# A change to a kernel

A Trainium2 kernel in raw Bass. Each change is traced through the code before it is run; then its result is given, and at the end why.

## The inputs

From the reference program:

~~~python
D_MODEL = 1024
BATCH = 1
SEQ = 256
DEPTH = 2
CHUNK = 64
Q_BLOCK = 128
ROPE_THETA = 10000.0
EPS = 1e-6
A_HEADS = 4
A_HEAD_DIM = 64
A_V_DIM = 2 * A_HEAD_DIM
B_HEADS = 8
B_KV_HEADS = 2
B_HEAD_DIM = 64
WINDOW = 128
WINDOW_CHUNKS = WINDOW // CHUNK
A_Q = A_HEADS * 2 * A_HEAD_DIM
A_K = A_HEADS * 2 * A_HEAD_DIM
A_V = A_HEADS * A_V_DIM
B_Q = B_HEADS * B_HEAD_DIM
B_K = B_KV_HEADS * B_HEAD_DIM
B_V = B_KV_HEADS * B_HEAD_DIM
L0_IN = A_Q + A_K + A_V + B_Q + B_K + B_V
L0_OUT = A_V + B_Q
L0_SPLIT = (A_Q, A_Q + A_K, A_Q + A_K + A_V, A_Q + A_K + A_V + B_Q,
            A_Q + A_K + A_V + B_Q + B_K)
C_HEADS = 16
C_Q_RANK = 256
C_KV_RANK = 128
C_NOPE = 64
C_ROPE = 32
C_V = 64
C_QK = C_NOPE + C_ROPE
C_IN = C_Q_RANK + C_KV_RANK + C_ROPE
C_OUT = C_HEADS * C_V
D_FF = 2816
N_EXPERTS = 8
TOP_K = 2
D_FF_EXPERT = 3584
kernel_name = "hybrid_diff_swa_mla_moe_trunk"
_drawn_inputs = setup_inputs
def setup_inputs(seed: int = 0) -> dict:
    key = jax.random.key(seed)
    ks = jax.random.split(key, 32)
    def w(k, shape, fan_in):
        return jax.random.normal(k, shape, jnp.float32) * fan_in ** -0.5
    def gain(k, n):
        return 1.0 + 0.05 * jax.random.normal(k, (n,), jnp.float32)
    return {
        "x": jax.random.normal(ks[0], (BATCH, SEQ, D_MODEL), jnp.float32),
        "l0_norm_attn": gain(ks[1], D_MODEL),
        "l0_w_in": w(ks[2], (D_MODEL, L0_IN), D_MODEL),
        "l0_a_q_norm": gain(ks[3], A_HEAD_DIM),
        "l0_a_k_norm": gain(ks[4], A_HEAD_DIM),
        "l0_a_lambda": 0.1 * jax.random.normal(ks[5], (4, A_HEAD_DIM), jnp.float32),
        "l0_a_subln": gain(ks[6], A_V_DIM),
        "l0_b_q_norm": gain(ks[7], B_HEAD_DIM),
        "l0_b_k_norm": gain(ks[8], B_HEAD_DIM),
        "l0_b_sinks": 0.5 * jax.random.normal(ks[9], (B_HEADS,), jnp.float32),
        "l0_w_out": w(ks[10], (L0_OUT, D_MODEL), L0_OUT),
        "l0_norm_ffn": gain(ks[11], D_MODEL),
        "l0_ffn_w_gu": w(ks[12], (D_MODEL, 2 * D_FF), D_MODEL),
        "l0_ffn_w_down": w(ks[13], (D_FF, D_MODEL), D_FF),
        "l1_norm_attn": gain(ks[14], D_MODEL),
        "l1_c_w_in": w(ks[15], (D_MODEL, C_IN), D_MODEL),
        "l1_c_q_lora_norm": gain(ks[16], C_Q_RANK),
        "l1_c_kv_lora_norm": gain(ks[17], C_KV_RANK),
        "l1_c_w_uq": w(ks[18], (C_Q_RANK, C_HEADS * C_QK), C_Q_RANK),
        "l1_c_w_ukv": w(ks[19], (C_KV_RANK, C_HEADS * (C_NOPE + C_V)), C_KV_RANK),
        "l1_c_q_norm": gain(ks[20], C_QK),
        "l1_c_k_norm": gain(ks[21], C_QK),
        "l1_c_w_out": w(ks[22], (C_OUT, D_MODEL), C_OUT),
        "l1_norm_ffn": gain(ks[23], D_MODEL),
        "l1_router": w(ks[24], (D_MODEL, N_EXPERTS), D_MODEL),
        "l1_exp_w_gu": w(ks[25], (N_EXPERTS, D_MODEL, 2 * D_FF_EXPERT), D_MODEL),
        "l1_exp_w_down": w(ks[26], (N_EXPERTS, D_FF_EXPERT, D_MODEL), D_FF_EXPERT),
    }
def setup_inputs(seed=0):
    import zlib
    import numpy as np
    out = dict(_drawn_inputs(seed))
    spreads = {}
    factors = {'l0_b_q_norm': 4.691,
     'l0_b_k_norm': 4.711,
     'l0_b_sinks': 8.0,
     'l1_c_q_lora_norm': 3.955,
     'l1_c_kv_lora_norm': 3.08,
     'l1_c_q_norm': 8.0,
     'l1_c_k_norm': 4.146}
    for name, (base, spread) in spreads.items():
        noise = np.random.default_rng([zlib.crc32(name.encode()), seed]).standard_normal(out[name].shape)
        drawn = base * np.exp(spread * noise) if base else spread * noise
        out[name] = __import__('jax').numpy.asarray(drawn.astype(out[name].dtype))
    for name, factor in factors.items():
        out[name] = (out[name] * factor).astype(out[name].dtype)
    return out
~~~

## The kernel

This version passes the check below. Parts that the changes do not touch are left out, as marked.

~~~python
import math
import numpy as np
import concourse.bass as bass
from concourse import mybir
from contextlib import ExitStack
P = 128
D = 1024
SEQ = 256
NT = SEQ // P
KC = D // P
CHUNK = 64
EPS = 1e-6
# ... lines 13 to 18 left out
C_HEADS, C_NOPE, C_ROPE, C_V = 16, 64, 32, 64
C_QK = C_NOPE + C_ROPE
# ... lines 21 to 23 left out
NE, FFE = 8, 3584
LAM_INIT = 0.8 - 0.6 * math.exp(-0.3 * 0)
NEG = -1.0e30
COLS = 512
RING = 6
# ... lines 29 to 54 left out
        for kind in ("ffn_g", "ffn_u"):
# ... lines 56 to 63 left out
GROUP = 32
SETS = 3
CHUNKS_DN = 4
def expert_order():
    order = [("gu", k, c) for k in range(2) for c in range(KC)]
    order += [("d", 0, m) for m in range(CHUNKS_DN)]
    order += [("gu", 2, c) for c in range(KC)]
    order += [("d", 1, m) for m in range(CHUNKS_DN)]
    order += [("gu", 3, c) for c in range(KC // 2)]
    order += [("d", 2, m) for m in range(CHUNKS_DN)]
    return order + [("d", 3, m) for m in range(CHUNKS_DN // 2)]
EXP = expert_order()
# ... lines 76 to 83 stand in the diff
GROUPS_AT = (3, 2, 3, 3, 2, 3, 3, 2)
RANK_AT = (4, 0, 1, 5, 2, 3, 6)
PASSES = 3
assert len(UQ) == SLOTS and NU % LOOP_HOMES == 0
assert min(GROUPS_AT[0], NG) * GROUP + (PASSES - 1) * CAP >= SEQ
assert SEQ * 2 // 5 <= 64 + (PASSES - 1) * CAP
def runs_of(quarters):
    runs = []
    for j, o in enumerate(quarters):
        if runs and runs[-1][1] + (j - runs[-1][0]) * COLS == o:
            runs[-1] = (runs[-1][0], runs[-1][1], j + 1)
        else:
            runs.append((j, o, j + 1))
    return runs
# ... lines 98 to 104 stand in the diff
GATHER_AT = {0: (1, 2), 1: (2, 4), 3: (4, 6), 5: (6, 8)}
GATHERS = {0: (0, 1)} | {i0: (i0, i1) for i0, i1 in GATHER_AT.values()}
def block_of(slot):
    b = max(b for b in range(len(BLOCK0) - 1) if BLOCK0[b] <= slot)
    return b, slot - BLOCK0[b]
def gather_banks(i0, i1):
    if i0 == 0:
        return 4, 5
    return (0, 1) if SLOT0[i1] - SLOT0[i0] <= 128 else (0, 1, 2, 7)
def gathered_through(i):
    return sum(len(gather_banks(*ij)) for i0, ij in GATHERS.items() if i0 <= i)
def gather_of(i):
    return max(i0 for i0 in GATHERS if i0 <= i)
def groups_before(p, i):
    if p == 0:
# ... lines 120 to 127 stand in the diff
        return 4 * sum(at < i for at in SCATTER_AT) + (4 if i > NE else 0)
    return 4 * len(SCATTER_AT) + 4 + 4 * (NE + 1) * (p - 1) + 4 * i
def loop_transfers(n):
    return NU // LOOP_HOMES, n // LOOP_HOMES + 1
STREAM = IN0 + OUT0 + FFN + IN1 + UKV + UQ + OUT1
# ... lines 133 to 140 left out
U0 = len(STREAM)
SLAB_HOMES = 15
RING_FIRST = 2
HOME_OF = [14] + [(U0 - RING + i) % RING for i in range(RING_FIRST)]
HOME_OF += range(SLAB_HOMES, SLAB_HOMES + LATE_HOMES)
HOME_OF += [(U0 - RING + i) % RING for i in range(RING_FIRST, RING)]
# ... lines 147 to 167 stand in the diff
    return PIECE if piece[0].startswith("ffn_d") else (piece[3] - piece[2]) * piece[4]
X_NORM0, X_MERGE0, X_NORM1 = 0, 4, 8
X_FFN = 12
X_NORM2 = X_FFN + NT * FFN_CHUNKS
X_LORA = X_NORM2 + 4
# ... lines 173 to 179 stand in the diff
def piece_halves(u):
    name, _, c0, c1, w = STREAM[u]
# ... lines 182 to 198 left out
def build(nc, A):
# ... lines 200 to 202 left out
    with ctx:
        def sb(name, shape, dt=f32):
            return ctx.enter_context(nc.sbuf_tensor(name, shape, dt))
        def sem(name):
            return ctx.enter_context(nc.semaphore(name))
        sb("slab", [P, 15 * PIECE])
        arena = sb("arena", [P, 17696])
# ... lines 210 to 248 left out
        def home(k):
            if k < SLAB_HOMES:
                return homes[:, k, :]
# ... lines 252 to 260 stand in the diff
        v1 = arena1[:, 3072:3072 + NT * 1024].rearrange("p (t n) -> p t n", t=NT)
        triu = arena1[:, 0:P]
# ... lines 263 to 270 left out
        onehot_gated = home(SLAB_HOMES + 1)[:, 0:NT * NE * CAP].rearrange("p (t e s) -> p t e s", t=NT, e=NE)
# ... lines 272 to 292 left out
        gate = arena3[:, 0:1536].rearrange("p (g n) -> p g n", g=NG)
# ... lines 294 to 309 left out
        PS = ctx.enter_context(nc.psum_tensor("PS", [P, 8, COLS], f32))
# ... lines 311 to 323 left out
        used = sem("pieces_used")
# ... lines 325 to 362 left out
        pv_done = sem("pv_done")
# ... lines 364 to 374 left out
        onehot_ready = sem("onehot_ready")
        scat_transposed = sem("scat_transposed")
        scat_ready = sem("scat_ready")
        gates_out = sem("gates_by_slot_out")
# ... lines 379 to 385 stand in the diff
        gate_ready = sem("gate_ready")
        half_silu = sem("half_silu")
# ... lines 388 to 397 left out
        order_ready = sem("order_ready")
# ... lines 399 to 406 left out
        def _(sp):
            def load(u, src, n):
                if u >= RING:
# ... lines 410 to 417 stand in the diff
                sp.dma_start(home(HOME_OF[q]), A["expert_tiles"][e, n]).then_inc(home_loaded[q], 16)
            for t in range(NT):
                sp.dma_start(x[:, t, :], A["x"][0, t * P:(t + 1) * P, :]).then_inc(x_loaded[t], 16)
            for u, piece in enumerate(STREAM):
                n = piece_floats(piece)
                load(u, A["dense_tiles"][u, :, 0:n], n)
            def first_free(m):
# ... lines 425 to 434 stand in the diff
                    sp.wait_ge(used, U0 - (U0 - 1 - (k - RING)) % SLOTS)
                else:
                    sp.wait_ge(used, U0)
            def expert_at(i):
                return sp.value_load(ids_i[0:1, i:i + 1], min_val=0, max_val=NE - 1)
            def main_pass():
                e = 0
                for i in range(NE):
                    if i:
                        if i == 1:
                            sp.wait_ge(order_ready, 1)
# ... lines 446 to 452 stand in the diff
                        fill(place(m), n, e)
            def more_pass(p):
                for i in range(NE):
                    e = expert_at(i) if i else 0
                    for n in range(NU):
                        m = i * NU + n
                        if m >= LOOP_HOMES:
                            sp.wait_ge(used, U0 + p * NE * NU + m - LOOP_HOMES + 1)
                        fill(LOOP_Q[m % LOOP_HOMES], n, e)
            def store(p):
                for q in range(4):
                    t, c = q % 2, slice(q // 2 * COLS, (q // 2 + 1) * COLS)
                    sp.wait_ge(scat_added, scatters_before(p + 1, 0) - 3 + q)
                    sp.dma_start(A["out"][0, t * P:(t + 1) * P, c], x[:, t, c]).then_inc(stored, 16)
            main_pass()
            sp.wait_ge(flag_ready, 1)
            most = sp.value_load(nmax_i[0:1, 0:1], min_val=0, max_val=SEQ)
            store(0)
            with sp.If(most > 0):
                for p in range(1, PASSES):
                    sp.wait_ge(stored, 64 * p)
                    more_pass(p)
                    store(p)
                sp.wait_ge(stored, 64 * PASSES)
            sp.wait_ge(stored, 64)
        @block.gpsimd
        def _(pool):
# ... lines 480 to 537 left out
            half = C_ROPE // 2
# ... lines 539 to 565 left out
        def _(a):
# ... lines 567 to 571 left out
            def split_piece(u, n):
                a.wait_ge(ring_loaded[u % RING], 16 * (u // RING + 1))
                if u >= SLOTS:
                    a.wait_ge(used, u - SLOTS + 1)
# ... lines 576 to 588 left out
            def after(u, task=None):
                if task is not None:
                    a.wait_ge(used, u + 1)
                    task()
                split_ahead(u)
            def split_bank(i, dst, src):
                a.wait_ge(transposed, i + 1)
                a.activation(dst, src, ACT.Copy).then_inc(hi_split, 1)
            def split_half(i, t, g, b):
                split_bank(i, hT_hi[:, 4 * g:4 * g + 4, t * P:(t + 1) * P], bank(b).rearrange("p (c n) -> p c n", c=4))
            def gained_half(t, g, b):
                a.wait_ge(transposed, X_NORM0 + 2 * g + t + 1)
                for c in range(4 * g, 4 * g + 4):
                    ins = a.activation(hT_hi[:, c, t * P:(t + 1) * P], bank(b)[:, (c % 4) * P:(c % 4 + 1) * P], ACT.Copy,
                                       scale=gains[:, c:c + 1])
# ... lines 604 to 756 left out
            for t in range(NT):
                if t == 0:
                    a.wait_ge(first_tile, F_IN1)
                else:
                    a.wait_ge(used, first(IN1) + len(IN1))
# ... lines 762 to 774 left out
            for t in range(NT):
# ... lines 776 to 778 left out
                else:
                    a.wait_ge(used, first(UKV) + 1)
                kb = k1[:, t, :].rearrange("p (s n) -> p s n", n=C_QK)
                o = R_OFF[R_LORA + t]
                for n in range(4):
                    src = bank(4 * t + n).rearrange("p (s n) -> p s n", n=C_NOPE + C_V)
                    a.activation(kb[:, 4 * n:4 * n + 4, 0:C_NOPE], src[:, :, 0:C_NOPE], ACT.Copy,
                                 scale=stat[:, o + 1:o + 2]).then_inc(k_ready, 1)
# ... lines 787 to 793 left out
            def query_copies(t):
# ... lines 795 to 797 left out
                else:
                    a.wait_ge(used, first(UQ) + len(UQ))
                o = R_OFF[R_LORA + t]
                for n in range(3):
                    a.activation(q1[t][:, n * COLS:(n + 1) * COLS], bank(4 * t + n), ACT.Copy,
                                 scale=stat[:, o:o + 1]).then_inc(q_evac, 1)
# ... lines 804 to 808 left out
            def last_values():
                vb = v1[:, 1, :].rearrange("p (s n) -> p s n", n=C_V)
                o = R_OFF[R_LORA + 1]
                for n in range(4):
                    src = bank(4 + n).rearrange("p (s n) -> p s n", n=C_NOPE + C_V)
                    ins = a.activation(vb[:, 4 * n:4 * n + 4, :], src[:, :, C_NOPE:], ACT.Copy,
                                       scale=stat[:, o + 1:o + 2])
# ... lines 816 to 841 left out
            for t in range(NT):
                o = R_OFF[R_NORM3 + t]
                a.wait_ge(rstd_ready, R_NORM3 + t + 1)
                a.activation(h[:, t, :], x[:, t, :], ACT.Copy, scale=stat[:, o:o + 1]).then_inc(h_ready, 1)
            a.wait_ge(router_step, 1)
            for t in range(NT):
                o = R_OFF[R_NORM3 + t]
                a.activation(rt[:, NE * t:NE * (t + 1)], rt[:, 16 + NE * t:16 + NE * (t + 1)], ACT.Exp,
                             scale=stat[:, o:o + 1]).then_inc(logit_exp, 1)
            def copy_tokens(i0):
                i0, i1 = GATHERS[i0]
                n, banks = SLOT0[i1] - SLOT0[i0], gather_banks(i0, i1)
                per_bank = KC // len(banks)
                xT = tokens_in[:, 0:KC * n].rearrange("p (c n) -> p c n", c=KC)
                for q, b in enumerate(banks):
                    a.wait_ge(gathered, gathered_through(i0) - len(banks) + q + 1)
                    for j in range(per_bank):
                        c = per_bank * q + j
                        a.activation(xT[:, c, :], bank(b)[:, j * n:(j + 1) * n], ACT.Copy,
                                     scale=gains[:, G_MOE + c:G_MOE + c + 1]).then_inc(xT_ready, 1)
            def copy_tokens_loop(p, i, e=None):
                xT = tokens_in[:, 0:KC * CAP].rearrange("p (c n) -> p c n", c=KC)
                for b in range(2):
                    a.wait_ge(gathered, per(gathered_through(NE) + 2 * (NE * (p - 1) + i) + b + 1, e, 2))
                    for j in range(4):
                        c = 4 * b + j
                        a.activation(xT[:, c, :], bank(b)[:, j * CAP:(j + 1) * CAP], ACT.Copy,
                                     scale=gains[:, G_MOE + c:G_MOE + c + 1]).then_inc(xT_ready, 1)
            def copy_scatters():
# ... lines 871 to 876 left out
                for t in range(NT):
                    o = 256 + P * t
                    a.activation(last_weights[t][0:64, :], bank(5)[0:64, o:o + P], ACT.Copy).then_inc(scat_ready, 1)
            def split_results(b):
                n = BLOCK0[b + 1] - BLOCK0[b]
                a.wait_ge(slot_gated, 2)
                a.activation(y_hi[0:n, :], y_blocks[b % 2][0:n, :], ACT.Copy, scale=slot_gates[0:n, b:b + 1])\
                    .then_inc(y_hi_ready, 1)
            def copy_scatters_loop(p):
                for b in range(4):
                    a.wait_ge(scat_transposed, 3 + 4 * (p - 1) + b + 1)
                    a.activation(scatT_all[0:CAP, 2 * b:2 * b + 2, :],
                                 bank(SCAT_BANKS[b])[0:CAP, :].rearrange("p (e n) -> p e n", e=2), ACT.Copy)\
# ... lines 890 to 895 stand in the diff
                    if g < ng - 1:
                        a.wait_ge(set_summed, per(sets_b + (ng - 1) * k + g + 1, e, 4 * (NG - 1)))
                    else:
                        a.wait_ge(used, per(ub + last + 1, e, NU))
                if p == 0 and i in SCATTER_AT:
                    a.wait_ge(y_ready, 2 * gb)
                    split_results(SCATTER_AT[i])
# ... lines 903 to 911 stand in the diff
                        a.wait_ge(scat_ready, SCATS + 4 * p)
                        a.activation(scatT[0:CAP, :], scatT_all[0:CAP, bass.ds(e, 1) if not isinstance(e, int) else
                                                                slice(e, e + 1), :]
# ... lines 915 to 924 stand in the diff
                elif p and not last:
                    copy_tokens_loop(p, i + 1, e)
                for g in range(ng):
                    if g < ng - 1:
                        a.wait_ge(y_summed, per(gb - NE * p - i + g + 1, e, NG - 1))
                    else:
                        a.wait_ge(used, per(ub + NU, e, NU))
                    a.activation(gate[64:P, g, :], PS[64:P, 3 + g, :], ACT.Copy).then_inc(y_odd, 1)
# ... lines 933 to 945 left out
        def _(v):
# ... lines 947 to 970 left out
            def after(u, task=None):
                if task is not None:
                    v.wait_ge(used, u + 1)
# ... lines 974 to 989 left out
            def mean_square(r, inv, cols=None):
                s = stat[:, R_OFF[r]:R_OFF[r] + R_COLS[r]]
                v.tensor_scalar(s, s, inv, EPS, ALU.mult, ALU.add).then_inc(ms_ready, 1)
# ... lines 993 to 1008 left out
            def attention(s0, kind, ahead, i0):
                def front(i):
# ... lines 1011 to 1015 left out
                    scale = q_scale[:, 1, t, 4 * j:4 * j + 4].rearrange("p (s m) -> p m s", s=2)
# ... lines 1017 to 1028 left out
                    else:
                        link(ins)
                        link(v.tensor_reduce(fields[:, 0], sc[:, :, :, 0:nk], AX.X, ALU.max))
                        v.tensor_tensor(fields[:, 1], fields[:, 0], scale, ALU.mult).then_inc(bias_ready, 1)
                def sink_of(k, j):
                    return sinks[:, k, :].rearrange("p (m s) -> p m s", m=2)[:, :, 2 * j - 4:2 * j - 2]
                def back(i):
# ... lines 1036 to 1040 left out
                    if kind == "C":
                        v.tensor_reduce(fields[:, 2], probs[:, i % 2, :, :, 0:nk].rearrange("p s m n -> p m s n"),
                                        AX.X, ALU.add).then_inc(probs_summed, 1)
# ... lines 1044 to 1049 left out
                    else:
# ... lines 1051 to 1056 left out
                        for s in range(2):
                            p0, p1 = probs[:, i % 2, s, 0, 0:nk], probs[:, i % 2, s, 1, 0:nk]
                            v.scalar_tensor_tensor(out=p0, in0=p1, scalar=sm[:, 28 + s:29 + s], in1=p0,
                                                   op0=ALU.mult, op1=ALU.add).then_inc(probs_ready, 1)
# ... lines 1061 to 1063 left out
                def final(t, g):
                    v.wait_ge(pv_done, s0 + 8 * t + 4 * g + 4)
# ... lines 1066 to 1268 left out
            half = C_ROPE // 2
            def key_sums(t):
# ... lines 1271 to 1275 left out
                v.tensor_scalar(s, s, k_rope[:, t, 64:65], 1.0 / C_QK, ALU.add, ALU.mult).then_inc(ms_ready, 1)
# ... lines 1277 to 1362 left out
            def add_scattered(n, b, e=None):
                v.wait_ge(scattered, per(n + 1, e, 4))
                xs = x[:, n % 2, n % 4 // 2 * COLS:(n % 4 // 2 + 1) * COLS]
                v.tensor_tensor(xs, xs, bank(b), ALU.add).then_inc(scat_added, 1)
            sorted_slot, sorted_gates = rt[:, 440:456], rt[:, 456:472]
            ranks, cnt, over, ids = rt[:, 472:479], rt[:, 480:488], rt[:, 488:496], rt[:, 496:504]
            def mark_slots(i0, i1, slots):
                n = GROUP * GROUPS_AT[i0]
                for t in range(NT):
                    v.tensor_tensor(packed[:, t, SLOT0[i0]:SLOT0[i1]].rearrange("p (e s) -> p e s", s=n),
                                    bc(iota[:, 0:n], 1, i1 - i0),
                                    bc(slots[:, 8 * t + i0:8 * t + i1], 2, n), ALU.is_equal)\
                        .then_inc(onehot_ready, 1)
            def gate_last_slots():
                for t in range(NT):
                    v.tensor_scalar(last_gated[:, t, :], packed[:, t, SLOT0[NE - 1]:SLOT0[NE]],
                                    sorted_gates[:, 8 * t + NE - 1:8 * t + NE], None, ALU.mult).then_inc(onehot_ready, 1)
            def gates_by_slot():
# ... lines 1381 to 1383 left out
                for r, b0, b1 in ((P, 0, last), (n, last, last + 1)):
                    by_expert = PS[0:r, 7, NE * b0:NE * b1].rearrange("p (b e) -> p b e", e=NE)
                    link(v.tensor_tensor(by_expert, by_expert, slot_of[0:r, b0:b1, :], ALU.mult))
                    v.tensor_reduce(slot_gates[0:r, b0:b1], by_expert, AX.X, ALU.add).then_inc(slot_gated, 1)
# ... lines 1388 to 1395 left out
            def mark_slots_loop(p):
                for t in range(NT):
                    v.tensor_tensor(onehot[:, t, :, :], bc(iota[:, 0:CAP], 1, NE),
                                    bc(sorted_slot[:, 8 * t:8 * t + NE], 2, CAP), ALU.is_equal)\
                        .then_inc(onehot_ready, 1)
                v.wait_ge(onehot_ready, MARKS + NT + 4 * (p - 1) + 2)
                for t in range(NT):
                    v.tensor_tensor(onehot_gated[:, t, :, :], onehot[:, t, 0:NE, :],
                                    bc(sorted_gates[:, 8 * t:8 * t + 8], 2, CAP), ALU.mult).then_inc(onehot_ready, 1)
# ... lines 1405 to 1426 left out
            v.tensor_copy(ids_i[0:1, 1:NE], ids[0:1, 1:NE]).then_inc(order_ready, 1)
# ... lines 1428 to 1436 left out
            link(v.tensor_reduce(rt[:, 52:54], gates3, AX.X, ALU.add))
            link(v.reciprocal(rt[:, 54:56], rt[:, 52:54]))
            link(v.tensor_tensor(gates3, gates3, bc(rt[:, 54:56], 2, NE), ALU.mult))
            link(v.tensor_copy(sorted_gates.rearrange("p (t e) -> p t e", t=NT)[:, :, 0:1], gates3[:, :, 0:1]))
# ... lines 1441 to 1467 stand in the diff
                def turned(k):
                    if p or i or k:
                        v.wait_ge(aT_ready, per(4 * gb + ng * k, e, 4 * NG))
# ... lines 1471 to 1502 stand in the diff
                    if 0 < g <= ng:
                        v.wait_ge(half_silu, per(hb + ng * SETS + g, e, 4 * NG))
# ... lines 1505 to 1511 stand in the diff
                        turn(SETS, g - 2, P)
                for n in range(2):
                    for g in range(ng):
                        if n == 0:
                            v.wait_ge(y_odd, per(gb + g + 1, e, NG))
                        b, o = (0, GROUP * g) if p else block_of(SLOT0[i] + GROUP * g)
                        r = GROUP * n
                        v.tensor_tensor(y_blocks[b % 2][o:o + GROUP, n * COLS:(n + 1) * COLS],
                                        gate[64 + r:64 + r + GROUP, g, :], PS[r:r + GROUP, 3 + g, :], ALU.add)\
# ... lines 1521 to 1528 left out
            with v.If(most > 0):
                for p in range(1, PASSES):
# ... lines 1531 to 1536 left out
                    else:
                        v.tensor_scalar(sorted_slot, sorted_slot, -float(CAP), None, ALU.add).then_inc(router_step, 1)
# ... lines 1539 to 1545 left out
        def _(pe):
# ... lines 1547 to 1564 left out
            def project(pieces, bank_of, ready):
                u0 = first(pieces)
                for i, (_, n, c0, c1, w) in enumerate(pieces):
# ... lines 1568 to 1570 left out
                    ins.then_inc(used, 1)
# ... lines 1572 to 1582 left out
            def attention(s0, kind, pieces, i0, between=None):
                m0, u0 = s0 // 4, first(pieces)
                def scores(i):
# ... lines 1586 to 1589 left out
                    for s in range(2):
                        p = 2 * (i % 4) + s
                        for m in range(2):
                            if kind == "AB":
                                r = slice(m * HD, (m + 1) * HD)
                                q = qkT0[r, p if p < 4 else 8 + p - 4, t * P:(t + 1) * P]
                                kk = qkT0[r, 4 + p if p < 4 else 12, 0:nk]
                            else:
                                q = qT1[0:C_QK, 2 * p + m, t * P:(t + 1) * P]
                                kk = kT1[0:C_QK, 2 * p + m, 0:nk]
# ... lines 1600 to 1616 left out
                def values(i):
# ... lines 1618 to 1621 left out
                    if i == 12:
                        pe.wait_ge(lo_split, i0 + 1)
# ... lines 1624 to 1640 left out
                    ins.then_inc(pv_done, 1)
# ... lines 1642 to 1671 left out
                pe.wait_ge(lo_split, i0 + 2)
# ... lines 1673 to 1709 left out
            def rest_of_out(pieces, i0, updated, banks):
                u0 = first(pieces)
                for i in range(2):
                    pe.wait_ge(lo_split, i0 + 3 + i)
                    piece_products(u0 + i, 1, bank(6)).then_inc(used, 1)
                piece_products(u0 + 2, 0, bank(1))
                piece_products(u0 + 2, 1, bank(7)).then_inc(used, 1)
                first_halves(updated, banks)
                piece_products(u0 + 3, 0, bank(1)).then_inc(first_tile, 1)
                piece_products(u0 + 3, 1, bank(7)).then_inc(used, 1)
# ... lines 1720 to 1730 left out
            for i, (name, k, c0, c1, w) in enumerate(FFN):
# ... lines 1732 to 1772 left out
                ins.then_inc(used, 1)
# ... lines 1774 to 1787 left out
            piece_products(u, 1, bank(5)[:, 0:C_IN]).then_inc(used, 1)
# ... lines 1789 to 1795 left out
            piece_products(u + 1, 1, bank(5)[:, 0:C_IN]).then_inc(used, 1)
            u = first(UKV)
            for t in range(NT):
# ... lines 1799 to 1809 left out
                ins.then_inc((first_tile, used)[t], 1)
            for t in range(NT):
                pe.wait_ge((v_copied, v_ready)[t], 1)
                for n in range(len(UQ)):
# ... lines 1814 to 1820 left out
                    if t:
                        ins.then_inc(used, 1)
# ... lines 1823 to 1883 left out
            def gather(i0):
                pe.wait_ge(h_ready, NT)
# ... lines 1886 to 1892 stand in the diff
                        for t in range(NT):
                            cc = per_bank * q + c
                            ins = pe.matmul(bank(b)[:, c * n:(c + 1) * n], h[:, t, cc * P:(cc + 1) * P],
                                            packed[:, t, SLOT0[i0]:SLOT0[i1]], start=t == 0, stop=t == NT - 1)
# ... lines 1897 to 1909 left out
            def scatter(weights, y, n, banks, halves=(0, 1)):
                for half in halves:
                    for t in range(NT):
                        pe.matmul(bank(banks[2 * half + t]), weights[t][0:n, :],
                                  y[0:n, half * COLS:(half + 1) * COLS], start=True, stop=True).then_inc(scattered, 1)
# ... lines 1915 to 1924 left out
            def transpose_scatters():
                pe.wait_ge(onehot_ready, MARKS + NT)
# ... lines 1927 to 1940 left out
            def transpose_scatters_loop(p):
                pe.wait_ge(onehot_ready, MARKS + NT + 4 * p)
# ... lines 1943 to 1948 left out
            def tokens_T(k, m, j, g):
                b = 2 * m + j
                return act_T[k % 2][:, g, GROUP * b:GROUP * (b + 1)]
# ... lines 1952 to 1957 stand in the diff
                    i0, i1 = GATHERS[gather_of(i)]
                    width, o = SLOT0[i1] - SLOT0[i0], SLOT0[i] - SLOT0[i0]
                xT = tokens_in[:, 0:KC * width].rearrange("p (c n) -> p c n", c=KC)
                for n, (kind, k, c) in enumerate(EXP):
                    if kind == "gu" and k == 0:
                        if p == 0 and i == 0:
                            pe.wait_ge(xT_ready, c + 1)
                        elif p == 0 and c == 0:
# ... lines 1966 to 1977 stand in the diff
                        pe.wait_ge(home_loaded[q], 16 * main_transfers(i * NU + n))
                    else:
                        q = LOOP_Q[n % LOOP_HOMES]
                        every, so_far = loop_transfers(n)
                        pe.wait_ge(home_loaded[q], per(16 * (MAIN_LANDED[q] + every * NE * (p - 1) + so_far), e, 16 * every))
                    k_home = HOME_OF[q]
# ... lines 1984 to 1990 stand in the diff
                                    before = 0 if p else min(g + 1, GROUPS_AT[i - 1]) - GROUPS_AT[i - 1]
                                else:
                                    before = None
                                if before is not None:
                                    pe.wait_ge(act_ready, per(ab + before, e, 4 * NG))
# ... lines 1996 to 2002 stand in the diff
                                ins.then_inc(set_summed, 1)
                        else:
                            if c == 0:
                                pe.wait_ge(aT_ready, per(4 * gb + ng * k + g + 1, e, 4 * NG))
                            end = n == NU - 1
                            for q in range(4):
                                ins = pe.matmul(PS[GROUP * q:GROUP * (q + 1), 3 + g, :], tokens_T(k, c, q // 2, g),
                                                quarter(k_home, q), start=k == 0 and c == 0, stop=end)
                            if end and g < ng - 1:
                                ins.then_inc(y_summed, 1)
                    ins.then_inc(used, 1)
                    if kind == "gu" and k == 0 and c == KC - 1:
                        if p:
                            pe.wait_ge(y_ready, per(p + 2 * gb, e, 2 * NG))
                            pe.wait_ge(scatT_ready, per(1 + NE * (p - 1), e, 1))
                            scatter([scatT[:, 0:P], scatT[:, P:2 * P]], y_exp, CAP, ADD_BANKS)
# ... lines 2019 to 2031 stand in the diff
                            gather_loop(e + 1)
            token_clock(3, 2)
            pe.wait_ge(onehot_ready, 2)
# ... lines 2035 to 2039 left out
            for half in range(2):
                pe.wait_ge(y_ready, 2 * groups_before(1, 0) - (0 if half else GROUPS_AT[-1]))
                scatter(last_weights, y_blocks[SPLIT_BLOCKS % 2], BLOCK0[-1] - BLOCK0[-2], LAST_BANKS, (half,))
            pe.wait_ge(flag_ready, 1)
            most = pe.value_load(nmax_i[0:1, 0:1], min_val=0, max_val=SEQ)
            with pe.If(most > 0):
                for p in range(1, PASSES):
                    pe.wait_ge(onehot_ready, MARKS + NT + 4 * (p - 1) + 2)
# ... lines 2048 to 2097 left out
    for n, (kind, k, c) in enumerate(EXP):
# ... lines 2099 to 2131 left out
~~~

## The check

Each version is built for the chip and then run in the instruction-level simulator with its race detector on. The run must end, and the outputs must be finite and agree with the reference within bounds. A version can fail by a data race, a semaphore race, a deadlock, NaN or inf, wrong values, a read of memory that it has not written, or a refusal by the build. The simulator fills memory that was never written with NaN and refuses most reads of bytes that still belong to an earlier tile.

## Change 1, to the kernel above

~~~diff
--- before.py
+++ after.py
@@ -76,8 +76,9 @@
 NU = len(EXP)
 HOMES = 18
 LATE_HOMES = 3
-ONCE = ((0, COLS, 3104, 3616), (4224, 4896, 5408, 5920), (6432, 6944, 7456, 7968))
-FIRST = HOMES + len(ONCE)
+EARLY = ((3104, 3616, 5472, 5984), (768, 16928, 4288, 4960))
+EARLY_USES = 4
+PLACES = HOMES + len(EARLY)
 LOOP_HOMES = 14
 NG = 3
 CAP = NG * GROUP
@@ -98,7 +99,8 @@
 SLOT0 = [GROUP * sum(GROUPS_AT[:i]) for i in range(NE + 1)]
 RUNS = ((0, 1), (1, 2), (2, 4), (4, 5), (5, 7), (7, 8))
 BLOCK0 = (0, 128, 256, 384, 512, 608, SLOT0[NE])
-SCATTER_AT = {2: 0, 3: 1, 5: 2, 6: 3, 7: 4}
+SCATTER_AT = {3: 0, 4: 1, 5: 2, 6: 3, 7: 4}
+TURN_AT = 2
 MARKS = NT * len(RUNS)
 SPLIT_BLOCKS = len(BLOCK0) - 2
 SCATS = SPLIT_BLOCKS + NT
@@ -120,8 +122,9 @@
         return sum(GROUPS_AT[:i])
     return sum(GROUPS_AT) + NG * (NE * (p - 1) + i)
 GU_BANKS = ((0, 1, 2), (6, 0, 1), (0, 1, 2), (0, 1, 2))
-def bank_user(k, g, ng):
-    uses = [(kk, gg) for kk in range(k) for gg in range(ng) if GU_BANKS[kk][gg] == GU_BANKS[k][g]]
+GU_BANKS0 = ((0, 1, 2), (6, 7, 0), (0, 1, 2), (0, 1, 2))
+def bank_user(banks, k, g, ng):
+    uses = [(kk, gg) for kk in range(k) for gg in range(ng) if banks[kk][gg] == banks[k][g]]
     return uses[-1] if uses else None
 def scatters_before(p, i):
     if p == 0:
@@ -147,21 +150,25 @@
 for _i in range(SLOTS):
     HOME_OF += [RING + (U0 - SLOTS + _i) % SLOTS, RING + SLOTS + (U0 - SLOTS + _i) % SLOTS]
 HOME_OF += [12, 13]
-ONCE_HOME = SLAB_HOMES + LATE_HOMES
-HOME_OF.insert(1 + RING_FIRST, ONCE_HOME + 2)
-for _i in range(2):
-    HOME_OF.insert(1 + RING_FIRST + 1 + LATE_HOMES + 2 + _i, ONCE_HOME + _i)
-assert len(HOME_OF) == FIRST and len(set(HOME_OF)) == FIRST
-KEPT = [m for m in range(FIRST) if HOME_OF[m] < ONCE_HOME]
+EARLY_HOME = SLAB_HOMES + LATE_HOMES
+for _i in range(len(EARLY)):
+    HOME_OF.insert(1 + RING_FIRST + LATE_HOMES + 2 + _i, EARLY_HOME + _i)
+assert len(HOME_OF) == PLACES and len(set(HOME_OF)) == PLACES
+KEPT = [q for q in range(PLACES) if HOME_OF[q] < EARLY_HOME]
+ALL_ROUNDS = EARLY_USES * PLACES
+LAST_EARLY = ALL_ROUNDS - PLACES + max(q for q in range(PLACES) if HOME_OF[q] >= EARLY_HOME)
 def place(m):
-    return m if m < FIRST else KEPT[(m - FIRST) % HOMES]
+    return m % PLACES if m < ALL_ROUNDS else KEPT[(m - ALL_ROUNDS) % HOMES]
 def freed_by(m):
-    return KEPT[m - FIRST] if m < FIRST + HOMES else m - HOMES
+    if m < ALL_ROUNDS:
+        return m - PLACES
+    return ALL_ROUNDS - PLACES + KEPT[m - ALL_ROUNDS] if m < ALL_ROUNDS + HOMES else m - HOMES
 def main_transfers(m):
-    if m < FIRST:
-        return len(runs_of(ONCE[HOME_OF[m] - ONCE_HOME])) if HOME_OF[m] >= ONCE_HOME else 1
-    return 2 + (m - FIRST) // HOMES
-LOOP_Q = [q for q in range(FIRST) if HOME_OF[q] < SLAB_HOMES][:LOOP_HOMES]
+    if m < ALL_ROUNDS:
+        k = HOME_OF[m % PLACES]
+        return (m // PLACES + 1) * (len(runs_of(EARLY[k - EARLY_HOME])) if k >= EARLY_HOME else 1)
+    return EARLY_USES + 1 + (m - ALL_ROUNDS) // HOMES
+LOOP_Q = [q for q in range(PLACES) if HOME_OF[q] < SLAB_HOMES][:LOOP_HOMES]
 def first(pieces):
     return STREAM.index(pieces[0])
 def piece_floats(piece):
@@ -173,7 +180,7 @@
 X_MERGE1 = X_LORA + 2
 X_NORM3 = X_MERGE1 + 4
 X_ACT = NT * FFN_CHUNKS
-MAIN_LANDED = [main_transfers(max(m for m in range(NE * NU) if place(m) == q)) for q in range(FIRST)]
+MAIN_LANDED = [main_transfers(max(m for m in range(NE * NU) if place(m) == q)) for q in range(PLACES)]
 F_OUT0, F_UP, F_FFN, F_IN1, F_UKV, F_UQ, F_OUT1 = 1, 2, 3, 6, 7, 8, 9
 GAIN_AT = {"ffn_g": KC, "ffn_u": KC, "w_in1": 2 * KC, "w_uq": 4 * KC, "w_ukv": 4 * KC + 2}
 G_MOE, N_GAINS = 3 * KC, 4 * KC + 3
@@ -252,9 +259,9 @@
             o = 2048 + (k - SLAB_HOMES) * PIECE
             return arena2[:, o:o + PIECE]
         def quarter(k, j):
-            if k < ONCE_HOME:
+            if k < EARLY_HOME:
                 return home(k)[:, j * COLS:(j + 1) * COLS]
-            o = ONCE[k - ONCE_HOME][j]
+            o = EARLY[k - EARLY_HOME][j]
             return arena[:, o:o + COLS]
         z = arena1[:, 0:NT * L0_IN].rearrange("p (t n) -> p t n", t=NT)
         k1 = arena1[:, 0:NT * 1536].rearrange("p (t n) -> p t n", t=NT)
@@ -379,7 +386,7 @@
         slot_gated = sem("gates_by_slot")
         y_hi_ready = sem("y_hi_ready")
         y_lo_ready = sem("y_lo_ready")
-        home_loaded = [sem(f"home_loaded{i}") for i in range(FIRST)]
+        home_loaded = [sem(f"home_loaded{i}") for i in range(PLACES)]
         set_summed = sem("set_summed")
         odd_copied = sem("odd_copied")
         set3_added = sem("set3_added")
@@ -410,8 +417,8 @@
                     sp.wait_ge(lo_ready, 2 * (u - RING + 1))
                 sp.dma_start(ring[:, u % RING, 0:n], src).then_inc(ring_loaded[u % RING], 16)
             def fill(q, n, e):
-                if HOME_OF[q] >= ONCE_HOME:
-                    for j0, o, j1 in runs_of(ONCE[HOME_OF[q] - ONCE_HOME]):
+                if HOME_OF[q] >= EARLY_HOME:
+                    for j0, o, j1 in runs_of(EARLY[HOME_OF[q] - EARLY_HOME]):
                         sp.dma_start(arena[:, o:o + (j1 - j0) * COLS],
                                      A["expert_tiles"][e, n, :, j0 * COLS:j1 * COLS]).then_inc(home_loaded[q], 16)
                     return
@@ -425,10 +432,10 @@
                 k = HOME_OF[m]
                 if m == 0:
                     sp.wait_ge(used, first(FFN) + len(FFN))
-                elif k >= ONCE_HOME + 2 or SLAB_HOMES <= k < ONCE_HOME:
+                elif k >= EARLY_HOME:
+                    sp.wait_ge(pv_done, 32)
+                elif k >= SLAB_HOMES:
                     sp.wait_ge(scored, 16)
-                elif k >= ONCE_HOME:
-                    sp.wait_ge(pv_done, 32)
                 elif k < RING:
                     sp.wait_ge(lo_ready, 2 * (U0 - (U0 - 1 - k) % RING))
                 elif k < RING + 2 * SLOTS:
@@ -446,7 +453,7 @@
                         e = expert_at(i)
                     for n in range(NU):
                         m = i * NU + n
-                        if m < FIRST:
+                        if m < PLACES:
                             first_free(m)
                         else:
                             sp.wait_ge(used, U0 + freed_by(m) + 1)
@@ -890,6 +897,7 @@
                         .then_inc(scat_ready, 1)
             def expert(p, i, e, ng, last):
                 ub = U0 + (NE * p + i) * NU
+                gu_banks = GU_BANKS if p or i else GU_BANKS0
                 gb = groups_before(p, i)
                 sets_b = 4 * (gb - NE * p - i)
                 def set_done(k, g, last):
@@ -903,9 +911,11 @@
                 for k in range(SETS):
                     for g in range(ng):
                         set_done(k, g, EXP.index(("gu", k, KC - 1)))
-                        a.activation(gate[0:64, g, :], PS[0:64, GU_BANKS[k][g], :], ACT.Tanh, scale=0.5)\
+                        if p == 0 and i == 0 and k == 1:
+                            a.wait_ge(half_silu, g + 1)
+                        a.activation(gate[0:64, g, :], PS[0:64, gu_banks[k][g], :], ACT.Tanh, scale=0.5)\
                             .then_inc(gate_ready, 1)
-                    if k == 0 and p == 0 and i == 1:
+                    if k == 0 and p == 0 and i == TURN_AT:
                         copy_scatters()
                     if k == 0 and p:
                         a.wait_ge(scattered, per(scatters_before(p, i) + 4, e, 4))
@@ -915,10 +925,10 @@
                                      .rearrange("p e n -> p (e n)"), ACT.Copy).then_inc(scatT_ready, 1)
                 for g in range(ng):
                     set_done(SETS, g, EXP.index(("gu", SETS, KC // 2 - 1)))
-                    a.activation(gate[0:64, g, :], PS[64:P, GU_BANKS[SETS][g], :], ACT.Copy).then_inc(odd_copied, 1)
+                    a.activation(gate[0:64, g, :], PS[64:P, gu_banks[SETS][g], :], ACT.Copy).then_inc(odd_copied, 1)
                 for g in range(ng):
                     a.wait_ge(set3_added, per(gb + g + 1, e, NG))
-                    a.activation(PS[0:GROUP, GU_BANKS[SETS][g], :], gate[0:GROUP, g, :], ACT.Tanh, scale=0.5)\
+                    a.activation(PS[0:GROUP, gu_banks[SETS][g], :], gate[0:GROUP, g, :], ACT.Tanh, scale=0.5)\
                         .then_inc(gate_ready, 1)
                 if p == 0 and i in GATHER_AT:
                     copy_tokens(i + 1)
@@ -1441,27 +1451,29 @@
             for t in range(NT):
                 pick(sorted_slot[:, 8 * t + 1:8 * t + NE], slot[:, 8 * t + 1:8 * t + NE])
                 pick(sorted_gates[:, 8 * t + 1:8 * t + NE], gates[:, 8 * t + 1:8 * t + NE])
+            mark_slots(*RUNS[1], sorted_slot)
             def mark_later_slots():
-                v.wait_ge(used, U0 + max(m for m in range(FIRST) if HOME_OF[m] >= ONCE_HOME) + 1)
-                for run in RUNS[1:]:
+                v.wait_ge(used, U0 + LAST_EARLY + 1)
+                for run in RUNS[2:]:
                     mark_slots(*run, sorted_slot)
                 v.wait_ge(onehot_ready, MARKS)
                 gate_last_slots()
-            def silu_first(k, g):
+            def silu_first(gu_banks, k, g):
                 for j in range(2):
                     c = slice(256 * j, 256 * (j + 1))
                     ins = v.scalar_tensor_tensor(out=act_exp[64 * j:64 * (j + 1), g, :], in0=gate[0:64, g, c], scalar=1.0,
-                                                 in1=PS[0:64, GU_BANKS[k][g], c], op0=ALU.add, op1=ALU.mult)
+                                                 in1=PS[0:64, gu_banks[k][g], c], op0=ALU.add, op1=ALU.mult)
                 ins.then_inc(half_silu, 1)
-            def silu_second(k, g):
+            def silu_second(gu_banks, k, g):
                 for j in range(2):
                     half, c = act_exp[64 * j:64 * (j + 1), g, :], slice(256 * j, 256 * (j + 1))
-                    ins = v.scalar_tensor_tensor(out=half, in0=half, scalar=0.5, in1=PS[64:P, GU_BANKS[k][g], c],
+                    ins = v.scalar_tensor_tensor(out=half, in0=half, scalar=0.5, in1=PS[64:P, gu_banks[k][g], c],
                                                  op0=ALU.mult, op1=ALU.mult)
                 ins.then_inc(act_ready, 1)
             def expert(p, i, e, ng):
                 gb = groups_before(p, i)
                 hb, ab = 4 * gb, X_ACT + 4 * gb
+                gu_banks = GU_BANKS if p or i else GU_BANKS0
                 def turn(k, g, n):
                     v.wait_ge(act_ready, per(ab + ng * k + g + 1, e, 4 * NG))
                     v.transpose(act_T[k % 2][:, g, 0:n], act_exp[:, g, 0:n]).then_inc(aT_ready, 1)
@@ -1471,32 +1483,32 @@
                 if p == 0 and i in SCATTER_AT:
                     split_results(SCATTER_AT[i], list(SCATTER_AT).index(i))
                 for k in range(SETS):
-                    if k == 1 and p == 0 and i == 1:
+                    if k == 1 and p == 0 and i == TURN_AT:
                         gates_by_slot()
-                    if k == 1 and p == 0 and i == 0:
-                        mark_later_slots()
                     turned(k)
                     for g in range(ng + 2):
                         if g < ng:
                             v.wait_ge(gate_ready, per(hb + ng * k + g + 1, e, 4 * NG))
-                            silu_first(k, g)
+                            silu_first(gu_banks, k, g)
                         if 0 < g <= ng:
                             v.wait_ge(half_silu, per(hb + ng * k + g, e, 4 * NG))
-                            silu_second(k, g - 1)
+                            silu_second(gu_banks, k, g - 1)
                         if g > 1:
                             turn(k, g - 2, 256)
                     if k == 0 and (p or i in SCATTER_AT):
                         for q in range(4):
                             add_scattered(scatters_before(p, i) + q, ADD_BANKS[q], e)
+                if p == 0 and i == 1:
+                    mark_later_slots()
                 for g in range(ng):
                     v.wait_ge(odd_copied, per(gb + g + 1, e, NG))
-                    v.tensor_tensor(gate[0:64, g, :], gate[0:64, g, :], PS[0:64, GU_BANKS[SETS][g], :], ALU.add)\
+                    v.tensor_tensor(gate[0:64, g, :], gate[0:64, g, :], PS[0:64, gu_banks[SETS][g], :], ALU.add)\
                         .then_inc(set3_added, 1)
                 turned(SETS)
                 for g in range(ng + 2):
                     if g < ng:
                         v.wait_ge(gate_ready, per(hb + ng * SETS + g + 1, e, 4 * NG))
-                        b = GU_BANKS[SETS][g]
+                        b = gu_banks[SETS][g]
                         v.scalar_tensor_tensor(out=PS[GROUP:64, b, :], in0=PS[0:GROUP, b, :], scalar=1.0,
                                                in1=gate[0:GROUP, g, :], op0=ALU.add, op1=ALU.mult)\
                             .then_inc(half_silu, 1)
@@ -1505,7 +1517,7 @@
                         for j in range(4):
                             c = slice(P * j, P * (j + 1))
                             ins = v.scalar_tensor_tensor(out=act_exp[GROUP * j:GROUP * (j + 1), g - 1, 0:P],
-                                                         in0=PS[GROUP:64, GU_BANKS[SETS][g - 1], c], scalar=0.5,
+                                                         in0=PS[GROUP:64, gu_banks[SETS][g - 1], c], scalar=0.5,
                                                          in1=gate[GROUP:64, g - 1, c], op0=ALU.mult, op1=ALU.mult)
                         ins.then_inc(act_ready, 1)
                     if g > 1:
@@ -1886,7 +1898,7 @@
                 i0, i1 = GATHERS[i0]
                 n, banks = SLOT0[i1] - SLOT0[i0], gather_banks(i0, i1)
                 per_bank = KC // len(banks)
-                if 7 in banks:
+                if 7 in banks and i0 > TURN_AT:
                     pe.wait_ge(slot_gated, 2)
                 for q, b in enumerate(banks):
                     for c in range(per_bank):
@@ -1952,6 +1964,7 @@
             def expert(p, i, e, ng, last):
                 gb, sb_ = groups_before(p, i), scatters_before(p, i)
                 ab = X_ACT + 4 * gb
+                gu_banks = GU_BANKS if p or i else GU_BANKS0
                 if p:
                     width, o = CAP, 0
                 else:
@@ -1966,12 +1979,14 @@
                             pe.wait_ge(xT_ready, KC * sum(i0 <= i for i0 in GATHERS))
                         elif c == 0:
                             pe.wait_ge(xT_ready, per(KC * (len(GATHERS) + NE * (p - 1) + i + 1), e, KC))
+                    if kind == "gu" and k == 1 and c == 0 and p == 0 and i == 0:
+                        pe.wait_ge(order_ready, 1)
                     if kind == "d" and c == 0:
                         if k == 0 and p:
                             pe.wait_ge(scat_added, per(sb_ + 4, e, 4))
                         elif k == 0 and i in SCATTER_AT:
                             pe.wait_ge(scat_added, sb_ + 4)
-                        elif k == 0 and i == 1:
+                        elif k == 0 and i == TURN_AT:
                             pe.wait_ge(scat_ready, SCATS)
                     if p == 0:
                         q = place(i * NU + n)
@@ -1984,7 +1999,7 @@
                     for g in range(ng):
                         if kind == "gu":
                             if c == 0:
-                                user = bank_user(k, g, ng)
+                                user = bank_user(gu_banks, k, g, ng)
                                 if user:
                                     before = ng * user[0] + user[1] + 1
                                 elif k == 0 and (p or i):
@@ -1996,7 +2011,7 @@
                             end = c == (KC if k < SETS else KC // 2) - 1
                             for q in range(4):
                                 cc = c if k < SETS else 2 * c + q // 2
-                                ins = pe.matmul(PS[GROUP * q:GROUP * (q + 1), GU_BANKS[k][g], :],
+                                ins = pe.matmul(PS[GROUP * q:GROUP * (q + 1), gu_banks[k][g], :],
                                                 xT[:, cc, o + g * GROUP:o + (g + 1) * GROUP], quarter(k_home, q),
                                                 start=c == 0, stop=end)
                             if end and g < ng - 1:
@@ -2019,13 +2034,13 @@
                         elif i in SCATTER_AT:
                             pe.wait_ge(y_lo_ready, list(SCATTER_AT).index(i) + 1)
                             scatter_split(SCATTER_AT[i], ADD_BANKS)
-                        elif i == 1:
+                        elif i == TURN_AT:
                             pe.wait_ge(y_ready, 2 * gb)
                             transpose_scatters()
                     if kind == "d" and k == SETS - 1 and c == CHUNKS_DN - 2:
                         if p == 0 and i in GATHER_AT:
                             pe.wait_ge(act_ready, ab + ng * (SETS + 1))
-                            pe.wait_ge(onehot_ready, MARKS)
+                            pe.wait_ge(onehot_ready, MARKS if i else 2 * NT)
                             gather(i + 1)
                         elif p and not last:
                             pe.wait_ge(act_ready, per(ab + ng * (SETS + 1), e, 4 * NG))
~~~

### Trace

1. The diff, in order.
- The three once-used homes become two `EARLY` homes used four times; `PLACES` = 20.
- `SCATTER_AT` becomes {3..7: 0..4}, and `TURN_AT` = 2.
- `GU_BANKS0` gives expert 0 the banks (6,7,0) for set 1; `bank_user` takes the bank table.
- `place`, `freed_by`, `main_transfers`, `LOOP_Q` and `MAIN_LANDED` are rewritten.
- `quarter`, `home_loaded`, `fill` and `first_free` follow the new homes.
- ACT adds a `half_silu` wait in expert 0 set 1, and `copy_scatters` moves to expert 2.
- Vector marks run 1 early, the later runs at expert 1, and `gates_by_slot` moves to expert 2.
- PE changes the bank 7 wait in `gather`, adds an `order_ready` wait, moves the scatter transposes, and gathers expert 1 at `onehot_ready` 4.

2. Places. `NU` = 8+8+4+8+4+4+4+2 = 42. The old list has 18 homes, so `SLOTS` = 3. `HOME_OF` is: 0 → 14; 1,2 ring; 3-5 late; 6,7 ring; 8,9 early (homes 18, 19); 10,11 ring; 12-17 slots; 18,19 → homes 12,13. The length is 20, so the assert holds. `ALL_ROUNDS` = 80 and `LAST_EARLY` = 60+9 = 69.

3. Does `freed_by` name the last user of each place? m=20 gives 0, the same place. m=79 gives 59. m=80 has place `KEPT[0]` = 0 and is freed by 60. m=88 has place `KEPT[8]` = 10 and is freed by 70, the last all-rounds use of place 10. m=97 gives 60+19 = 79. m=98 has place 0 and is freed by 80. All agree.

4. Transfer counts. `runs_of((3104,3616,5472,5984))` gives two runs, 3104..4128 and 5472..6496. The other home gives four runs. For m=8 PE waits for 32, for m=68 for 128. For m=9 it waits for 64, for m=69 for 256. A kept place has 4 landed after m=79, and m=80 gives 5. Several DMAs share one semaphore in a round, but PE waits for the full sum, and `fill` of the next round waits for `used` of the last, which follows that full wait. No partial count can meet the wait. `MAIN_LANDED` uses the same function, and `LOOP_Q` skips early homes.

5. Does reuse of early homes overwrite live data? `packed` has row length 21*32 = 672. The homes leave gaps of 160 at 4128..4288 and 4800..4960, spaced by 672. That fits run 0 and run 1 (columns 0..160) for t=0 and t=1, with the remaining 512 columns of each in 4288..4800 and 4960..5472. The old homes left 96, which held run 0 only. So `mark_slots(*RUNS[1], ...)` lands outside the homes. The base offset of `packed` is left out, but the arithmetic matches in both versions.

6. The later runs. Expert 1 covers m=42..83; m=69 is `EXP[27]` = ("gu",2,7). Vector waits for `used` U0+70 after its set 2 loop, whose last group already needs that unit. There is no cycle. PE needs `MARKS` = 12 only at d2 of expert 1, after `act_ready` of set 3, which vector produces after marking.

7. `gather(1)` at expert 0 waits for 2*NT = 4 on `onehot_ready`: run 0 and run 1 are the first four increments, all from vector in order. It reads columns 96..160 only. Closed.

8. Other buffers in 768..1280, 3104..4128, 5472..6496 and 16928..17440 during experts 0 and 1: their declarations are left out. The printed first writers of `scatT_all`, `y_hi` and the slot gates now lie at expert 2 or later, past unit 69, and `last_gated` is written behind the `LAST_EARLY` wait. 17440 is below 17696, so no access leaves the arena. `first_free` now waits for `pv_done` 32, the end of layer 1 attention, for both homes.

9. Expert 0 banks, ng = 3. Set 1: g=0 bank 6 has no user, g=1 bank 7 none, g=2 bank 0 has user (0,0), waiting for `act_ready` +1. Set 2: g=0 bank 0 has last user (1,2), +6; g=1 bank 1 has (0,1), +2; g=2 bank 2 has (0,2), +3. Set 3 waits for +7, +8, +9. Every reuse follows the last vector read, which follows the ACT read.

10. Is `gate[0:64, g, :]` overwritten while silu of set 0 reads it? The old banks implied this through `act_ready`; banks 6 and 7 do not. The new `a.wait_ge(half_silu, g + 1)` demands exactly the set 0 `silu_first` of group g: 1, 2, 3. Set 2 follows `act_ready` 6, which follows all six half increments. Closed by that wait.

11. Bank 7 before set 1 of expert 0: `pe.wait_ge(order_ready, 1)` follows the vector's order computation. The printed vector lines after it use `rt` slices. Some lines between are left out. The increment precedes vector's expert 0, so no cycle forms, and SP already relied on it.

12. Bank 7 afterwards. `gather(2)` at expert 1 has width 6*32 = 192, so banks (0,1,2,7). Gates are not there yet, since they are made at expert 2, so dropping `slot_gated` is right. Expert 0's reads are covered by `act_ready` of expert 1. ACT's copies finish before expert 2's `xT_ready` wait, ahead of the gate products. `gather(4)` at expert 3 has i0 = 4 > 2 and waits for `slot_gated` 2, met in expert 2.

13. Expert 2 has three groups where expert 1 had two. `transpose_scatters` waits for `y_ready` 2*gb, and d0 waits for `scat_ready` SCATS. ACT copies `bank(5)`, and the count of 3 transposed banks fits 3,4,5, which are the y banks and idle in that window. The rest of the bank list is left out. Vector's `gates_by_slot` comes before set 1, after PE's products at the end of set 0, so no loop of waits.

14. `y_blocks` reuse. Slots start at 0,96,160,256,352,416,512,608. Block 0 is complete after expert 1, and expert 3 first writes block 2 into buffer 0 at its end, after block 0 is split in expert 3. Block 1 is complete after expert 2, split in expert 4, and block 3 first written at expert 4's end. Blocks 2, 3, 4 at experts 5, 6, 7 follow the same way. There are still five scatters, so the counts 4*5 stand.

15. Forecast. The riskiest new accesses are set 1 of expert 0, closed by the `half_silu` and `order_ready` waits, and early homes live until unit 69, closed by the moved marking and `TURN_AT`. No printed line shows a fault; the remaining doubt is arena overlap in left-out lines. A pass is expected.

Verdict before the run: it passes the check (chance of passing: 77 in 100).

### Result

The version passed the check. It also gave the right result on a Trainium2 chip.

## Why change 1 passed

A near version failed with a data race:

~~~text
RaceCondition: Single-core race (core 0)
WRITE(arena) without proper synchronization with prior op READ(arena) which is DVE instruction #543, but this WRITE is only synchronized with DVE instructions through #542.
Prior Instruction I-8636 : DVE TensorScalarPtr wait:S[gate_ready]>=3 out=[dt.float32@arena_set+16672:[[17696, 64], [1, 256]]] in=[dt.float32@arena_set+15648:[[17696, 64], [1, 256]], 1, dt.float32@PS_set+1024:[[4096, 64], [1, 256]]] op0=AluOpType.add reverse0=False op1=AluOpType.mult reverse1=False apply_transpose=False is_tensor_scalar_addr=False is_scalar_tensor_tensor=True is_tensor_tensor_scan=False negate_second_output=False 
[cut]
~~~

From that version to this one:

~~~diff
--- before.py
+++ after.py
@@ -912,4 +912,6 @@
                     for g in range(ng):
                         set_done(k, g, EXP.index(("gu", k, KC - 1)))
+                        if p == 0 and i == 0 and k == 1:
+                            a.wait_ge(half_silu, g + 1)
                         a.activation(gate[0:64, g, :], PS[0:64, gu_banks[k][g], :], ACT.Tanh, scale=0.5)\
                             .then_inc(gate_ready, 1)
~~~

The risky spot is expert 0's `gate`, which ACT refills for set 1 while DVE may still read set 0. `GU_BANKS0` puts set 1 in banks (6, 7, 0). Only group 2 has an earlier bank user, (0, 0), so PE's `c == 0` pass waits for one `act_ready` increment. ACT needs the finished set, so each set 1 copy inherits that one increment.

DVE issues `silu_first` for groups 0 and 1, then `silu_second` for group 0, which gives that increment, and only then `silu_first` for group 2. The message fits: DVE was ordered through #542, and #543 is the first half of `silu_first` for group 2 (`gate_ready>=3`, PS offset 1024 = bank 2, `gate` at arena 15648). The unnamed write is likely the set 1, group 2 Tanh.

The old table gave group 2 bank 1, whose user (0, 1) required two `act_ready` increments. The second is issued after `silu_first` of group 2.

The added `a.wait_ge(half_silu, g + 1)` asks for 3 at group 2, met only after both halves of that read. The rule, from the message and the code: an increment on a DVE compute instruction covers the DVE compute instructions up to it, not the next one. Set 2 is ordered by `act_ready` 6, and set 3 by `act_ready` 9. The chip run of the passing version gave the right result.

The trace in hindsight. Step 10 decided it, naming the right hazard and the right wait. Its reason is false in the second half: "The old banks implied this through act_ready; banks 6 and 7 do not." Bank 6 had no user in the old table either, and groups 0 and 1 stay covered by `act_ready` 1. The open read is group 2's: its set 1 sums now go to bank 0 instead of bank 1, so the needed count fell from 2 to 1. The other counts recompute, among them place 10 freed by 70, `LAST_EARLY` 69, `act_ready` 6, 2, 3 for set 2, and 192 gathered columns. Steps 8, 11 and 13 rested on left-out lines about arena buffers, bank 7 and the transposes. The pass settles those doubts for this input, in the simulator and in the chip's result.

To carry over. When a bank table is rotated, recount the semaphore value each bank reuse demands. Then check whether it still covers every read of other buffers, here `gate`, that the old and larger value ordered as a side effect.
